# A change to a kernel

A Trainium2 kernel in raw Bass. Each change is traced through the code before it is run; then its result is given, and at the end why.

## The inputs

From the reference program:

~~~python
D_MODEL = 1024
BATCH = 1
SEQ = 512
DEPTH = 1
DEC_BATCH = 1
DEC_SEQ = 32
PAST_LEN = 1024
CHUNK = 64
Q_BLOCK = 128
ML_CHUNK = CHUNK
ML_HEADS = 4
ML_DK = 128
ML_DV = 128
SC_W = 512
CONV_W = 3
DA_HEADS = 4
DA_DQK = 64
DA_DV = 2 * DA_DQK
BR_W = 512
N_BRANCH = 3
D_FF = 2816
EPS = 1e-6
SPLIT_SIZES = (ML_HEADS * ML_DK, ML_HEADS * ML_DK, ML_HEADS * ML_DV, ML_HEADS * ML_DV, ML_HEADS, ML_HEADS,
               SC_W, SC_W, SC_W,
               DA_HEADS * 2 * DA_DQK, DA_HEADS * 2 * DA_DQK, DA_HEADS * DA_DV,
               N_BRANCH * D_MODEL)
IN_WIDTH = sum(SPLIT_SIZES)
kernel_name = "hybrid_mlstm_shortconv_diffattn_stream_step"
_drawn_inputs = setup_inputs
def setup_inputs(seed: int = 0) -> dict:
    key = jax.random.key(seed)
    ks = jax.random.split(key, 24)
    nrm = jax.random.normal
    f = jnp.float32
    return {
        "x_prompt": nrm(ks[0], (BATCH, SEQ, D_MODEL), f),
        "x_sample": nrm(ks[1], (DEC_BATCH, DEC_SEQ, D_MODEL), f),
        "cache_k": nrm(ks[2], (DEPTH, DEC_BATCH, PAST_LEN, DA_HEADS, 2 * DA_DQK), f),
        "cache_v": nrm(ks[3], (DEPTH, DEC_BATCH, PAST_LEN, DA_HEADS, DA_DV), f),
        "state_C": 0.1 * nrm(ks[4], (DEPTH, DEC_BATCH, ML_HEADS, ML_DK, ML_DV), f),
        "state_n": 0.1 * nrm(ks[5], (DEPTH, DEC_BATCH, ML_HEADS, ML_DK), f),
        "state_m": 0.5 * nrm(ks[6], (DEPTH, DEC_BATCH, ML_HEADS), f),
        "state_conv": nrm(ks[7], (DEPTH, DEC_BATCH, CONV_W - 1, SC_W), f),
        "state_ffn": nrm(ks[8], (DEPTH, DEC_BATCH, CONV_W - 1, 2 * D_FF), f),
        "norm1": 1.0 + 0.02 * nrm(ks[9], (DEPTH, D_MODEL), f),
        "w_in": nrm(ks[10], (DEPTH, D_MODEL, IN_WIDTH), f) * D_MODEL ** -0.5,
        "b_if": jnp.stack([0.1 * nrm(ks[11], (DEPTH, ML_HEADS), f),
                           3.0 + 0.1 * nrm(ks[12], (DEPTH, ML_HEADS), f)], axis=1),
        "ml_norm": 1.0 + 0.02 * nrm(ks[13], (DEPTH, ML_HEADS, ML_DV), f),
        "w_sc_conv": nrm(ks[14], (DEPTH, CONV_W, SC_W), f) * CONV_W ** -0.5,
        "da_lambda": 0.1 * nrm(ks[15], (DEPTH, 4, DA_DQK), f),
        "da_norm": 1.0 + 0.02 * nrm(ks[16], (DEPTH, DA_DV), f),
        "w_branch": nrm(ks[17], (DEPTH, N_BRANCH, BR_W, D_MODEL), f) * BR_W ** -0.5,
        "w_out": nrm(ks[18], (DEPTH, D_MODEL, D_MODEL), f) * D_MODEL ** -0.5,
        "norm2": 1.0 + 0.02 * nrm(ks[19], (DEPTH, D_MODEL), f),
        "w_up": nrm(ks[20], (DEPTH, D_MODEL, 2 * D_FF), f) * D_MODEL ** -0.5,
        "w_fconv": nrm(ks[21], (DEPTH, CONV_W, 2 * D_FF), f) * CONV_W ** -0.5,
        "w_down": nrm(ks[22], (DEPTH, D_FF, D_MODEL), f) * D_FF ** -0.5,
        "norm_f": 1.0 + 0.02 * nrm(ks[23], (D_MODEL,), f),
    }
def setup_inputs(seed=0):
    import zlib
    import numpy as np
    out = dict(_drawn_inputs(seed))
    spreads = {}
    factors = {'state_n': 3.988,
     'state_m': 3.271,
     'ml_norm': 8.0,
     'da_norm': 7.165,
     'norm2': 2.753,
     'norm_f': 2.909}
    for name, (base, spread) in spreads.items():
        noise = np.random.default_rng([zlib.crc32(name.encode()), seed]).standard_normal(out[name].shape)
        drawn = base * np.exp(spread * noise) if base else spread * noise
        out[name] = __import__('jax').numpy.asarray(drawn.astype(out[name].dtype))
    for name, factor in factors.items():
        out[name] = (out[name] * factor).astype(out[name].dtype)
    return out
~~~

## The kernel

This version passes the check below. Parts that the changes do not touch are left out, as marked.

~~~python
import concourse.bass as bass
from concourse import mybir
from contextlib import ExitStack
F32 = mybir.dt.float32
F32R = mybir.dt.float32r
ALU = mybir.AluOpType
ACT = mybir.ActivationFunctionType
AX = mybir.AxisListType
P = 128
DM = 1024
KD = DM // P
TP, TS, PAST = 512, 32, 1024
S0 = TP
T = S0 + TS
HALF = T // 2
CUT = HALF - TS
TW = T + 4
TILES = [(0, P), (P, P), (2 * P, P), (3 * P, P), (S0, TS)]
H = 4
BW = 512
DFF = 2816
JF = DFF // P
JU = 2 * JF
EPS = 1e-6
# ... lines 25 to 30 left out
W_IN_AT = dict(mq=0, mk=512, mv=1024, mo=1536, sb=2056, sc=2568, sx=3080, dq=3592, dk=4104, dv=4616)
GATES_AT, BRANCH_AT = 2048, 5128
# ... lines 33 to 40 left out
def streaming_encoder_step(nc, x_prompt, x_sample, cache_k, cache_v, state_C, state_n, state_m, state_conv,
# ... lines 42 to 45 left out
    ORDER, block_of = [], {}
    def add(kind, *a):
        block_of[(kind, *a)] = len(block_of)
        ORDER.append((kind, a, block_of[(kind, *a)]))
    def unit(kind, *a):
        ORDER.append((kind, a, None))
# ... lines 52 to 173 left out
    last = pairs[-1]
# ... lines 175 to 179 left out
    for j in range(KD):
        add("wo", j)
    unit("norm", 1)
    for j in range(0, JF, 2):
        for part in range(2):
# ... lines 185 to 205 stand in the diff
        if kind == "p":
            pair, w = a
            if w in (1, 6, 7, 4):
                count["act"] += 1
# ... lines 210 to 213 left out
        elif n is not None:
            e = "dve" if kind in BY_DVE else "act"
# ... lines 216 to 222 left out
        if kind in ("tok", "tokS") and a[0][0] == "mk":
            early[0] += 1
            return (4 + early[0] % 4,)
        if kind in ("tok", "tokS", "gtr"):
# ... lines 227 to 236 left out
    for kind, a, n in ORDER:
# ... lines 238 to 249 left out
    def units_of(kind, a):
# ... lines 251 to 254 left out
        if kind == "mk":
            return [((("mk", a[0] // 2), half), 0, KQ, P * (a[0] % 2)) for half in range(2)]
        if kind == "wo":
            return [(("wo", a[0] // 2, half), 0, KQ, P * (a[0] % 2)) for half in range(2)]
        if kind == "pr":
# ... lines 260 to 267 stand in the diff
    T_MAKES, t_no = {}, {}
    for kind, a, n in ORDER:
        us = units_of(kind, a) if n is not None else []
# ... lines 271 to 288 left out
    both = [q for q in pairs if ITEMS.index((q, 0)) % NRAW + 1 == ITEMS.index((q, 1)) % NRAW]
# ... lines 290 to 305 left out
    def tmp_user(key, sem_name, value, row=None, rows=1):
        if row is None:
            row = 2 * pair_turn[0]
            pair_turn[0] ^= 1
        tmp_row[key] = row
        tmp_before[key] = [holder[r] for r in range(row, row + rows) if holder[r]]
        for r in range(row, row + rows):
            holder[r] = (sem_name, value)
    n_y = n_x = 0
    y_no = {}
    for kind, a, n in ORDER:
        if kind in ("wo", "dn"):
            r = {"wo": 1, "dn": 2}[kind]
            if a[0] < KD - 1:
# ... lines 320 to 325 stand in the diff
            q = a[0]
            if q[0] in ("mo", "sb"):
                n_y += 1
                y_no[q] = n_y
                tmp_user(q, "y_split", n_y, rows=2)
            elif q[0] == "sx":
                n_x += 1
                tmp_user(q, "x_used", n_x, rows=2)
            elif q[0] == "gt0":
                tmp_user(q, "dve_drained", drained[block_of[("pr", 0, 2 * q[1] + 1)]][1], rows=2)
# ... lines 336 to 343 left out
    with ctx:
        def sem(name):
            return ctx.enter_context(nc.semaphore(name))
# ... lines 347 to 349 left out
        def place(name, shape, at=None, dt=F32):
# ... lines 351 to 362 left out
        D = ctx.enter_context(nc.psum_tensor("D", [P, 4, 512], F32))
        X = ctx.enter_context(nc.psum_tensor("X", [P, 4, 512], F32))
# ... lines 365 to 377 left out
        ident, mean_w = ident_r[:].bitcast(F32), mean_r[:].bitcast(F32)
# ... lines 379 to 386 left out
        m_half = place("m_half", [P, 1])
# ... lines 388 to 396 left out
        ssx = place("ssx", [P, 5])
# ... lines 398 to 400 left out
        def at(offset, name, shape, dt=F32):
# ... lines 402 to 407 left out
        diag = at(36352, "diag", [P, 5, P])
# ... lines 409 to 417 left out
        row = {nm: rows_t[:, i, :] for i, nm in enumerate(("lf", "ig", "cum", "m", "u", "g", "inter", "em"))}
# ... lines 419 to 458 left out
        H_AT = A_AT
        h_h = place("h_h", [P, KD, T], H_AT, F32R)
        h_l = place("h_l", [P, KD, T], H_AT + 4 * KD * T, F32R)
        X_AT = H_AT + 8 * KD * T
        xT = place("xT", [P, KD, T], X_AT)
# ... lines 464 to 468 left out
        GG_AT = TMP_AT + 8 * TW
        g_h = place("g_h", [P, JF, T], GG_AT, F32R)
        g_l = place("g_l", [P, JF, T], GG_AT + 4 * JF * T, F32R)
        ffn_last = place("ffn_last", [P, 2, 2, JU], GG_AT + 8 * JF * T)
        assert GG_AT + 8 * JF * T + 16 * JU <= nc.sbuf_top
        ssum = {1: at(80544, "ssum1", [P, T]), 2: place("ssum2", [P, T], H_AT)}
        rstd = [tmp[:, 0, 0:T], tmp[:, 1, 0:T]]
        Y_AT = H_AT + 2 * up32(4 * T)
        fst = place("fst", [P, 2, P], Y_AT)
        cst = place("cst", [16, P], Y_AT + 1024)
        yst = place("yst", [P, 4, DM], Y_AT + 1536)
        yst_s = place("yst_s", [TS, DM], Y_AT + 1536 + 16 * DM)
# ... lines 481 to 506 left out
        S = sems
        def wait_drained(eng, n):
            e, v = drained[n]
            eng.wait_ge(S[e + "_drained"], v)
# ... lines 511 to 513 left out
        def wait_tmp_free(eng, key):
            for name, v in tmp_before[key]:
                eng.wait_ge(S[name], v)
        def tmp_of(key):
            return tmp[:, tmp_row[key], 0:T]
# ... lines 519 to 522 left out
        def banks(n):
            if len(banks_of[n]) == 1:
                return bank(banks_of[n][0])
            lo = banks_of[n][0]
            return (D if lo < 4 else X)[:, lo % 4:lo % 4 + 2, :]
        def dbuf(n):
            return banks(n)[:, :, 0:HALF]
# ... lines 530 to 532 left out
        def dst_of(pair, blk, half):
            name, jj = pair
            cols = slice(HALF * half, HALF * half + HALF)
# ... lines 536 to 543 left out
        def two(ap):
            return ap.rearrange("p (a b) -> p a b", a=2)
# ... lines 546 to 558 left out
        def whole_view(g):
            what, k0, m, c0 = UNITS[g]
# ... lines 561 to 596 left out
        def _(sp):
            for c in range(4):
                sp.dma_start(x_t[:, c, :], x_prompt[0, P * c:P * c + P, :]).then_inc(x_in[c], 16)
            def small(dst, src):
                sp.dma_start(dst, src).then_inc(S["small_in"], 16)
# ... lines 602 to 614 left out
            for i, item in enumerate(ITEMS):
                if i >= NRAW:
                    wait_item_read(sp, ITEMS[i - NRAW])
                kind, rows, width = item[0], slice(0, BW), 2 * P
                if kind in pair_no or kind[0] == "mk":
                    (name, jj), k = item
                    at_col = (BRANCH_AT + DM * int(name[2]) if name[:2] == "gt" else W_IN_AT[name]) + 2 * P * jj
                    src, rows = w_in[0], slice(BW * k, BW * k + BW)
                elif kind == "pr":
                    src, at_col = w_branch[0, item[1]], 2 * P * item[2]
                elif kind == "wo":
                    src, at_col, rows = w_out[0], 2 * P * item[1], slice(BW * item[2], BW * item[2] + BW)
                elif kind == "up":
                    src, at_col = w_up[0], DFF * item[1] + 2 * P * item[2]
                    rows = slice(BW * item[3], BW * item[3] + BW)
                else:
                    src, at_col, width = w_down[0], P * item[1], P
                    rows = slice(DM * item[2], min(DM * item[2] + DM, DFF))
                sp.dma_start(slot_of(item), src[rows, at_col:at_col + width].rearrange("(k p) f -> p k f", p=P))\
                    .then_inc(raw_in[i % NRAW], 16)
# ... lines 635 to 640 stand in the diff
            sp.wait_ge(S["out_m"], 32)
            sp.wait_ge(S["out_C"], 64)
            sp.wait_ge(S["state_out"], 64)
        @block.gpsimd
        def _(pool):
            g = nc.gpsimd
            chain = [0]
            def link(ins):
                chain[0] += 1
                ins.then_inc(S["pool_chain"], 1)
                pool.wait_ge(S["pool_chain"], chain[0])
# ... lines 652 to 654 left out
            g.memset(mean_w, 1.0 / DM).then_inc(S["const_ready"], 1)
# ... lines 656 to 658 left out
            g.memset(ssx[:], 1.0).then_inc(S["const_ready"], 1)
# ... lines 660 to 665 left out
            g.memset(m_half[:], -0.5).then_inc(S["const_ready"], 1)
            def rstd_small(x, scale, out, done):
                link(g.tensor_scalar(x, x, 1.0 / P, EPS, ALU.mult, ALU.add))
                link(g.tensor_tensor(x, x, m_half[0:x.shape[0], 0:1].to_broadcast(list(x.shape)), ALU.pow))
                g.tensor_tensor(out, x, scale, ALU.mult).then_inc(S[done], 1)
# ... lines 671 to 677 left out
            for kind, a, n in ORDER:
# ... lines 679 to 689 left out
                        g.tensor_copy(ssum[r][:], tmp_of(("sq", r, 0))).then_inc(S["sq_added"], 1)
# ... lines 691 to 695 left out
                        g.tensor_tensor(ssum[r][:], ssum[r][:], tmp_of(("sq", r, a[0])), ALU.add)\
                            .then_inc(S["sq_added"], 1)
                elif kind == "ml" and a[0] == "kw":
                    u, c = a[1], ML_ORDER[a[1]]
                    L = TILES[c][1]
# ... lines 701 to 753 left out
                elif kind == "at" and a[0] == "yc":
# ... lines 755 to 757 left out
                    if u == 0:
                        src = y_tmp[:, 0, :].rearrange("p (h t) -> p h t", h=H)
                        yh, yl = yc_h[:, :, S0:T], yc_l[:, :, S0:T]
# ... lines 761 to 763 left out
                    link(g.tensor_copy(yh, src))
                    g.tensor_tensor(yl, src, yh.bitcast(F32), ALU.subtract).then_inc(S["yc_split"], 1)
                elif kind == "left" and a[0] == 3:
                    pool.wait_ge(S["al_ready"], LEFT_AT[S4])
                    g.memset(mv_tok[:, :, :, P:P + 1], 1.0).then_inc(S["const_ready"], 1)
                    pool.wait_ge(S["const_ready"], 7)
# ... lines 770 to 778 stand in the diff
                    m = up_index[a]
                    buf = ups[m % 2]
                    wait_drained(pool, n)
# ... lines 782 to 799 left out
        def _(act):
            sc = nc.scalar
            chain = [0]
            def link(ins):
                chain[0] += 1
                ins.then_inc(S["act_chain"], 1)
                act.wait_ge(S["act_chain"], chain[0])
            act.dma_start(x_s[0:TS, :], x_sample[0]).then_inc(S["xs_in"], 16)
            act.wait_ge(S["const_ready"], 6)
            sc.activation(kap[:], m_half[:], ACT.Square)
            for i, c in enumerate(X_ORDER):
                L = TILES[c][1]
# ... lines 812 to 814 left out
                sc.activation(tmp[0:L].rearrange("p a b -> p (a b)")[:, 0:DM],
                              x_t[:, c, :] if c < 4 else x_s[0:TS, :], ACT.Square, accum_out=ssx[0:L, c:c + 1]).then_inc(S["sq_x"], 1)
# ... lines 817 to 824 left out
            def split(g):
# ... lines 826 to 833 left out
                else:
                    sc.activation(split_view(w_h, g), whole_view(g), ACT.Copy).then_inc(S["wh_ready"], 1)
# ... lines 836 to 839 left out
            def high_g(j):
                act.wait_ge(S["g_ready"], j + 1)
                sc.activation(g_h[:, j, :], acc[0][:, j % 2, 0:T], ACT.Copy).then_inc(S["gh_ready"], 1)
            def square_block(r, j, n):
                wait_drained(act, n)
                wait_tmp_free(act, ("sq", r, j))
                sc.activation(tmp_of(("sq", r, j)), xT[:, j, :], ACT.Square).then_inc(S["sq_done"], 1)
            for kind, a, n in ORDER:
# ... lines 848 to 851 left out
                if kind == "rstd" or (kind == "norm" and a[0] == 1):
                    if kind == "rstd":
                        act.wait_ge(S["dense_done"], n + 1)
                        r, src, done = 0, banks(n), "act_drained"
# ... lines 856 to 859 left out
                    sc.activation(rstd[r][:, S0:T], src[:, 1, 0:TS], ACT.Copy, scale=float(DM)).then_inc(S[done], 1)
# ... lines 861 to 863 left out
                elif kind == "wo":
                    j = a[0]
                    wait_drained(act, n)
                    sc.activation(h_h[:, j, :], xT[:, j, :], ACT.Copy, scale=vec[:, KD + j:KD + j + 1])\
                        .then_inc(S["hh_act"], 1)
# ... lines 869 to 874 stand in the diff
                        act.wait_ge(S["f_ready"], j + 1)
                        sc.activation(left_of(a_h, j), two(f_x[:, j, :]), ACT.Copy).then_inc(S["ah_ready"], 1)
                        if j in (0, KQ - 1):
# ... lines 878 to 880 left out
                elif kind == "left":
# ... lines 882 to 887 left out
                    elif a[0] == 3:
                        act.wait_ge(S["dense_done"], block_of[("mk", 3)] + 1)
                        high_left(S4)
                elif kind == "if":
                    act.wait_ge(S["dense_done"], n + 1)
# ... lines 893 to 896 left out
                elif kind == "mk":
                    act.wait_ge(S["dense_done"], n + 1)
                    sc.activation(two(mkT[:, a[0], :]), dbuf(n), ACT.Copy, scale=P ** -0.5)\
                        .then_inc(S["act_drained"], 1)
                elif kind in ("tok", "tokS"):
                    name, j = a[0]
                    src = banks(n)
                    act.wait_ge(S["dense_done"], n + 1)
                    if kind == "tokS":
                        if name == "dk":
                            dst = k_out[0:TS, 4, :].rearrange("p (h d) -> p h d", h=2)
                        else:
                            dst = {"mk": mk_tok, "mv": mv_tok, "dv": dv_tok}[name][0:TS, 4, 2 * j:2 * j + 2, 0:P]
                        sc.activation(dst, src[0:TS, 0:2 * P].rearrange("p (h d) -> p h d", h=2), ACT.Copy)\
                            .then_inc(S["act_drained"], 1)
                    else:
                        if name == "dk":
                            if j == 2:
                                act.wait_ge(S["out_k"], 32)
                            dst = k_out[:, 0:4, P * (j % 2):P * (j % 2) + P]
# ... lines 917 to 931 stand in the diff
                    act.wait_ge(S["dense_done"], n + 1)
                    f_before = {("mv", 1): ("mv", 0), ("dv", 0): ("mv", 1), ("dv", 1): ("dv", 0)}.get(q)
                    if f_before:
                        i = (f_before[0], 2 * f_before[1])
                        last = {1: ("tok", i), 6: ("tok", (i[0], i[1] + 1))}.get(w, ("tokS", f_before))
                        act.wait_ge(S["dense_done"], block_of[last] + 1)
# ... lines 938 to 943 left out
                    if w == 1 and q == ("sc", 0):
                        act.wait_ge(S["dense_done"], block_of[("pr", 0, KD - 1)] + 1)
                    sc.activation(dst_of(q, blk, half), chain_bank(q, w), ACT.Copy, scale=scale_of(q))\
                        .then_inc(S["act_drained"], 1)
                elif kind == "post" and a[1] == "tanh":
                    wait_pair(act, a[0])
                    sc.activation(tmp_pair(a[0]), tmp_pair(a[0]), ACT.Tanh, scale=0.5).then_inc(S["tanh_done"], 1)
# ... lines 951 to 965 left out
                elif kind == "pr" and a == (2, 5):
                    act.wait_ge(S["dense_done"], n_of(pairs[-1], 3) + 1)
                    act.dma_start(xT[:], x_spill).then_inc(S["x_back"], 16)
                elif kind == "rows" and a[0] == 0:
                    wait_drained(act, block_of[("if",)])
# ... lines 971 to 986 left out
                elif kind == "ml" and a[0] in ("w", "sq", "hm"):
                    sub, u = a
                    c = ML_ORDER[u]
                    col, L = TILES[c]
# ... lines 991 to 1000 left out
                    elif sub == "sq":
                        act.wait_ge(S["ml_rd"], u + 1)
                        for h in range(H):
                            last = sc.activation(ml_junk[0:L, P * h:P * h + P],
                                                 X[0:L, h // 2, 129 * (h % 2):129 * (h % 2) + P], ACT.Square,
                                                 scale=rden[0:L, h:h + 1], accum_out=ssq[0:L, h:h + 1])
                        last.then_inc(S["ml_ssq"], 1)
                    else:
                        act.wait_ge(S["ml_ht"], u + 1)
                        for h in range(H):
                            last = sc.activation(mqT[:, h, col:col + L], X[:, 3, P * h:P * h + L], ACT.Copy,
                                                 scale=vec[:, 36 + h:37 + h])
# ... lines 1013 to 1090 left out
        def _(dve):
            v = nc.vector
            chain = [0]
            def link(ins):
                chain[0] += 1
                ins.then_inc(S["dve_chain"], 1)
                dve.wait_ge(S["dve_chain"], chain[0])
            def split(g):
# ... lines 1099 to 1101 left out
                if g == 0:
                    dve.wait_ge(S["gates_zeroed"], 1)
                    for at_col, col in ((0, 0), (32, H)):
                        cols = slice(at_col, at_col + H)
# ... lines 1106 to 1148 left out
            for kind, a, n in ORDER:
                B = banks(n) if n is not None and kind != "p" else None
# ... lines 1151 to 1159 left out
                elif kind == "lam":
                    dve.wait_ge(S["vec_ready"], 1)
                    n, B = block_of[("small",)], banks(block_of[("small",)])
# ... lines 1163 to 1174 left out
                elif kind == "xT":
                    dve.wait_ge(S["dense_done"], n + 1)
                    c, (col, L) = a[0], TILES[a[0]]
                    for what in ("copy", "diag") if c != X_ORDER[-1] else ("diag", "copy"):
                        if what == "copy":
                            v.tensor_copy(xT0[:, :, col:col + L].rearrange("p (a j) t -> p a j t", a=2),
                                          B.rearrange("p a (j t) -> p a j t", j=4)[:, :, :, 0:L])\
                                .then_inc(S["dve_drained"], 1)
                        else:
                            dve.wait_ge(S["rs_x"], X_ORDER.index(c) + 1)
                            v.tensor_scalar(diag[0:L, c, 0:L], ident[0:L, 0:L], ssx[0:L, c:c + 1], None, ALU.mult)\
                                .then_inc(S["diag_ready"], 1)
                elif kind == "norm" and a[0] == 0:
                    wait_drained(dve, block_of[("rstd",)])
# ... lines 1189 to 1193 left out
                    for j in range(KD):
                        v.scalar_tensor_tensor(out=f_x[:, j, :], in0=xT0[:, j, :], scalar=vec[:, j:j + 1],
                                               in1=rstd[0], op0=ALU.mult, op1=ALU.mult).then_inc(S["f_ready"], 1)
# ... lines 1197 to 1203 left out
                elif kind == "left":
# ... lines 1205 to 1216 left out
                        low_left(S1)
                        dve.wait_ge(S["s_ready"], 4)
                        low_left(S2)
                    elif a[0] == 2:
# ... lines 1221 to 1259 stand in the diff
                    wait_drained(dve, n_of(q, {2: 1, 3: 6}.get(w, 7)))
                    out, src = dst_of(q, *{2: (0, 0), 3: (1, 0)}.get(w, (1, 1))), chain_bank(q, w if w in (2, 3) else 5)
                    v.scalar_tensor_tensor(out=out, in0=src, scalar=scale_of(q), in1=out, op0=ALU.mult, op1=ALU.add)\
                        .then_inc(S["dve_drained"], 1)
                elif kind == "rows" and a[0] == 0:
                    wait_drained(dve, block_of[("xT", X_ORDER[-1])])
                    link(v.memset(row["em"], 1.0))
                    for col, _ in TILES:
                        last = v.memset(row["em"][:, col:col + 1], 0.0)
                    last.then_inc(S["rows_dve"], 1)
                elif kind == "rows" and a[0] == 1:
                    dve.wait_ge(S["rows_act"], 1)
                    wait_drained(dve, block_of[("if",)])
# ... lines 1273 to 1283 left out
                    v.tensor_tensor(row["u"], row["cum"], row["m"], ALU.subtract).then_inc(S["rows_dve"], 1)
# ... lines 1285 to 1288 left out
                elif kind == "gtr":
                    dve.wait_ge(S["dense_done"], n + 1)
# ... lines 1291 to 1293 left out
                    last.then_inc(S["dve_drained"], 1)
                elif kind == "ml" and a[0] in ("qi", "pt", "rd", "c", "hn"):
                    sub, u = a
                    c = ML_ORDER[u]
                    col, L = TILES[c]
# ... lines 1299 to 1433 left out
                elif kind == "up":
# ... lines 1435 to 1438 left out
                    dve.wait_ge(S["dense_done"], n + 1)
# ... lines 1440 to 1446 left out
                    last.then_inc(S["dve_drained"], 1)
# ... lines 1448 to 1450 left out
                    v.scalar_tensor_tensor(out=ac, in0=u[:, 0:T + 2], scalar=fcw[:, 0, jj:jj + 1], in1=ac,
                                           op0=ALU.mult, op1=ALU.add).then_inc(S["conv_done"], 1)
                    if part == 1:
                        s = acc[0][:, j % 2, :]
                        dve.wait_ge(S["th_ready"], j + 1)
                        v.scalar_tensor_tensor(out=s[:, 0:T + 2], in0=tmp[:, tmp_row[("up", j)], 0:T + 2],
                                               scalar=1.0, in1=s[:, 0:T + 2], op0=ALU.add, op1=ALU.mult)\
# ... lines 1458 to 1460 left out
                        v.tensor_tensor(s[:, 0:TP], s[:, 0:TP], ac[:, 0:TP], ALU.mult)
                        v.tensor_tensor(s[:, S0:T], s[:, TP + 2:T + 2], ac[:, TP + 2:T + 2], ALU.mult)\
                            .then_inc(S["g_ready"], 1)
                elif kind == "state":
                    dve.wait_ge(S["dense_done"], n + 1)
                    v.tensor_copy(fst[0:2 * JU], B[0:2 * JU, 0, 0:2 * P].rearrange("p (g f) -> p g f", g=2))\
                        .then_inc(S["cst_ready"], 1)
                    v.tensor_copy(cst[:], B[0:16, 1, 0:P]).then_inc(S["cst_ready"], 1)
                    v.memset(kap[:], 0.0).then_inc(S["dve_drained"], 1)
# ... lines 1470 to 1476 stand in the diff
                    pe.wait_ge(S["wl_ready"], g + 1)
                    wh, wl = split_view(w_h, g), split_view(w_l, g)
                    for only in ((0, 1),) if halves is None else ((h,) for h in halves):
                        for k in range(UNITS[g][2]):
                            if wait_k:
# ... lines 1482 to 1488 stand in the diff
                    last.then_inc(S["dense_done" if g == us[-1] else "part_used"], 1)
            def plain_product(n, wait_k=None):
                kx = 0
                for g in units(n):
# ... lines 1493 to 1503 left out
                    last.then_inc(S["dense_done" if g == units(n)[-1] else "part_used"], 1)
            def gates_and_first_key(n_if, n_mk):
# ... lines 1506 to 1512 left out
                for kx in range(KD + 1):
                    if kx < KD:
# ... lines 1515 to 1518 left out
                        if kx == KD - 1:
                            last.then_inc(S["dense_done"], 1)
                    if kx:
# ... lines 1522 to 1524 left out
                        if kx % KQ == 0:
                            last.then_inc(S["dense_done" if kx == KD else "part_used"], 1)
# ... lines 1527 to 1543 left out
            def mean_square(r, part, out):
                pe.wait_ge(S[("sq_added", "sq_done")[part]], (KD - 1 + part) * r)
                src = tmp_of(("sq", r, KD - 1)) if part else ssum[r][:]
                for c, (col, L) in enumerate(TILES):
                    last = t.matmul(out[0:L, c:c + 1], src[:, col:col + L], mean_w[:, 0:1], start=True, stop=True)
                last.then_inc(S["norm_mm"], 1)
            def spread_rstd(out, before, tiles):
                for i, c in enumerate(tiles):
                    L = TILES[c][1]
                    pe.wait_ge(S["diag_ready"], before + i + 1)
# ... lines 1554 to 1562 left out
            for kind, a, n in ORDER:
# ... lines 1564 to 1566 left out
                B = banks(n) if n is not None and kind != "p" else None
                if kind == "small":
# ... lines 1569 to 1572 left out
                    t.transpose(B[:, 1, 66:132], small_c[0:66, 1, :], ident[0:66, 0:66])\
                        .then_inc(S["dense_done"], 1)
                elif kind == "xT":
# ... lines 1576 to 1579 left out
                    src = x_t[:, c, :] if c < 4 else x_s[0:TS, :]
                    for j in range(KD):
                        last = t.transpose(B[:, j // 4, P * (j % 4):P * (j % 4) + L], src[:, P * j:P * j + P],
                                           ident[0:L, 0:L])
                    last.then_inc(S["dense_done"], 1)
                    turn_over((0, 0, 0, 1, 0)[X_ORDER.index(c)])
                elif kind == "rstd":
                    turn_over(3)
                    spread_rstd(B, 0, X_ORDER).then_inc(S["dense_done"], 1)
# ... lines 1589 to 1600 stand in the diff
                    plain_product(n)
                elif kind == "p":
                    strassen_product(n, *a)
                elif kind == "pr":
# ... lines 1605 to 1610 left out
                    product(n, (ya_h, yb_h, yc_h)[br], (ya_l, yb_l, yc_l)[br], halves=pr_banks[("pr", br, j)][1])
                elif kind == "wo":
                    product(n, mg_h, mg_l, (lambda k: pe.wait_ge(S["merged_split"], k + 1)) if a[0] == 0 else None)
                elif kind == "up":
                    product(n, h_h, h_l, wait_h() if a == (0, 0) else None)
                    if a == (0, 0):
# ... lines 1617 to 1622 stand in the diff
                        if name == "mk":
                            wait_drained(pe, block_of[("mk", j)])
                        else:
                            wait_pair(pe, (name, j // 2))
                        for c in range(4):
                            last = t.transpose(B[:, P * c:P * c + P], src_tok(name, j)[:, P * c:P * c + P], ident[:])
                    else:
                        for i in range(2):
                            last = t.transpose(B[0:TS, P * i:P * i + P], src_tok(name, 2 * j + i)[:, S0:T], ident[:])
                    last.then_inc(S["dense_done"], 1)
                elif kind == "gtr":
# ... lines 1634 to 1637 left out
                    last.then_inc(S["dense_done"], 1)
                elif kind == "ml" and a[0] in ("lw", "s", "n", "h"):
                    sub, u = a
                    c = ML_ORDER[u]
                    col, L = TILES[c]
# ... lines 1643 to 1722 left out
                elif kind == "at" and a[0] in ("s", "t", "o", "y"):
# ... lines 1724 to 1755 left out
                    elif sub == "o":
                        pe.wait_ge(S["at_wt"], u + 1)
                        if u == 0:
                            pe.wait_ge(S["cv_in"], 16)
                            wait_drained(pe, block_of[("tokS", ("dv", 1))])
# ... lines 1761 to 1772 left out
                    else:
                        pe.wait_ge(S["at_on"], u + 1)
                        pe.wait_ge(S["at_wt"], min(u + 2, 17))
                        t.transpose(X[:, 2, 0:P], on[:, u % 2, :], ident[:]).then_inc(S["at_ot"], 1)
                elif kind == "state":
                    pe.wait_ge(S["hist_ready"], JU)
                    for s in range(2):
                        t.transpose(B[0:2 * JU, 0, P * s:P * s + P], ffn_last[:, s].rearrange("p r j -> p (r j)"),
# ... lines 1781 to 1794 stand in the diff
_OUTS = [(1, TP, DM), (1, TS, DM),
         (1, 1, TP, 4, 128), (1, 1, TP, 4, 128), (1, 1, 4, 128, 128), (1, 1, 4, 128), (1, 1, 4), (1, 1, 2, 512),
         (1, 1, 2, 2 * DFF),
         (1, 1, TS, 4, 128), (1, 1, TS, 4, 128), (1, 1, 4, 128, 128), (1, 1, 4, 128), (1, 1, 4), (1, 1, 2, 512),
# ... lines 1799 to 1809 left out
    for i, shape in enumerate(_OUTS):
# ... lines 1811 to 1814 left out
~~~

## The check

Each version is built for the chip and then run in the instruction-level simulator with its race detector on. The run must end, and the outputs must be finite and agree with the reference within bounds. A version can fail by a data race, a semaphore race, a deadlock, NaN or inf, wrong values, a read of memory that it has not written, or a refusal by the build. The simulator fills memory that was never written with NaN and refuses most reads of bytes that still belong to an earlier tile.

## Change 1, to the kernel above

~~~diff
--- before.py
+++ after.py
@@ -185,21 +185,35 @@
             add("up", j, part)
             add("up", j + 1, part)
     unit("last_g")
-    for j in range(KD):
+    for j in range(KD - 2):
         add("dn", j)
         if j == 1:
             add("state")
         if j >= 1:
             unit("yT", j - 1)
-    unit("mean")
-    unit("yT", KD - 1)
-    unit("norm", 2)
-    unit("scale")
+    add("dnh", KD - 2, 0)
+    unit("yT", KD - 3)
+    add("dnh", KD - 1, 0)
+    unit("yTh", KD - 2, 0)
+    add("dnh", KD - 2, 1)
+    unit("mean", 0)
+    unit("yTh", KD - 1, 0)
+    unit("scale", 0)
+    add("dnh", KD - 1, 1)
+    unit("yTh", KD - 2, 1)
+    unit("mean", 1)
+    unit("yTh", KD - 1, 1)
+    unit("mean", 2)
+    unit("scale", 1)
+    y_event = {("yTh", KD - 2, 0): KD - 2, ("yTh", KD - 1, 0): KD - 1, ("yTh", KD - 2, 1): KD, ("yTh", KD - 1, 1): KD + 1}
+    y_event.update({("yT", j): j for j in range(KD - 2)})
+    HALF_TILES = ((0, 1), (2, 3, 4))
+    half_no = {(KD - 2, 0): 1, (KD - 1, 0): 2, (KD - 2, 1): 3, (KD - 1, 1): 4}
     up_index = {a: m for m, a in enumerate(a for kind, a, _ in ORDER if kind == "up")}
     j_of, part_of = [a[0] for a in up_index], [a[1] for a in up_index]
     def n_of(pair, w):
         return block_of[("p", pair, w)]
-    BY_DVE = {"small", "xT", "gtr", "pr", "wo", "up", "dn", "state"}
+    BY_DVE = {"small", "xT", "gtr", "pr", "wo", "up", "dn", "dnh", "state"}
     drained, count = {}, {"act": 0, "dve": 0}
     merged_at = {q: max(n_of(q, 5), n_of(q, 7)) for q in pairs}
     for kind, a, n in ORDER:
@@ -260,8 +274,9 @@
             return [(("pr", a[0], a[1] // 2), 0, KQ, P * (a[1] % 2))]
         if kind == "up":
             return [(("up", a[1], a[0] // 2, half), 0, KQ, P * (a[0] % 2)) for half in range(2)]
-        if kind == "dn":
-            return [(("dn", a[0], third), k, m, 0) for third, k, m in ((0, 0, 4), (0, 4, 4), (1, 0, 4), (1, 4, 4),
+        if kind in ("dn", "dnh"):
+            again = (1,) if kind == "dnh" and a[1] else ()
+            return [(("dn", a[0], third, *again), k, m, 0) for third, k, m in ((0, 0, 4), (0, 4, 4), (1, 0, 4), (1, 4, 4),
                                                                       (2, 0, 3), (2, 3, 3))]
         return []
     UNITS, ITEMS, first_unit, unit_used, n_used, item_last = [], [], {}, [], 0, {}
@@ -320,6 +335,8 @@
                 tmp_user(("sq", r, a[0]), "sq_added", (KD - 1) * (r - 1) + a[0] + 1, row=a[0] % 2)
             else:
                 tmp_user(("sq", r, a[0]), "norm_mm", 2 * r, row=a[0] % 2)
+        elif kind == "dnh" and a[1] == 0:
+            tmp_user(("sq", 2, a[0]), "norm_mm", 4, row=a[0] % 2)
         elif kind == "norm" and a[0] == 1:
             tmp_user(("rstd", 1), "dve_drained", drained[block_of[("up", JF - 1, 1)]][1], row=1)
         elif kind == "p" and a[1] == 1:
@@ -635,6 +652,8 @@
             for c in range(3):
                 sp.wait_ge(S["y_dve"], c + 1)
                 sp.dma_start(y_p[0, P * c:P * c + P, :], yst[:, c, :]).then_inc(S["y_out"], 16)
+            sp.wait_ge(S["y_dve"], 4)
+            sp.dma_start(y_s[0], yst_s[0:TS, :]).then_inc(S["y_out"], 16)
             sp.wait_ge(S["y_out"], 5 * 16)
             sp.wait_ge(S["out_k"], 64)
             sp.wait_ge(S["out_v"], 64)
@@ -770,9 +789,13 @@
                     g.memset(ui_r[64:P].bitcast(F32), 0.0).then_inc(S["ui_zeroed"], 1)
                     pool.wait_ge(S["ui_zeroed"], 1)
                 elif kind == "norm" and a[0]:
-                    pool.wait_ge(S["rs_sum"], a[0])
+                    pool.wait_ge(S["rs_sum"], 1)
                     g.tensor_tensor(ssx[:], ssx[:], m_half[:].to_broadcast([P, 5]), ALU.pow)\
                         .then_inc(S["rs_ready"], 1)
+                elif kind == "mean" and a[0] != 1:
+                    pool.wait_ge(S["rs_sum"], 2 + a[0] // 2)
+                    s = ssx[:, 0:2] if a[0] == 0 else ssx[:, 2:5]
+                    g.tensor_tensor(s, s, m_half[:].to_broadcast(list(s.shape)), ALU.pow).then_inc(S["rs_ready"], 1)
                 elif kind == "up":
                     j, part = a
                     jj = j + JF * part
@@ -869,6 +892,11 @@
                     square_block(1, j, n)
                 elif kind == "dn":
                     square_block(2, a[0], n)
+                elif kind == "dnh":
+                    j, cols = a[0], slice(HALF * a[1], HALF * a[1] + HALF)
+                    wait_drained(act, n)
+                    wait_tmp_free(act, ("sq", 2, j))
+                    sc.activation(tmp_of(("sq", 2, j))[:, cols], xT[:, j, cols], ACT.Square).then_inc(S["sq_done"], 1)
                 elif kind == "norm" and a[0] == 0:
                     split(0)
                     for j in range(KD):
@@ -917,15 +945,12 @@
                         else:
                             dst = {"mk": mk_tok, "mv": mv_tok, "dv": dv_tok}[name][:, 0:4, j, 0:P]
                         sc.activation(dst, src.rearrange("p (c f) -> p c f", c=4), ACT.Copy).then_inc(S["act_drained"], 1)
-                elif kind == "scale":
-                    act.wait_ge(S["rs_ready"], 2)
-                    act.wait_ge(S["y_copied"], KD)
+                elif kind == "scale" and a[0] == 1:
+                    act.wait_ge(S["rs_ready"], 3)
+                    act.wait_ge(S["y_copied"], KD + 2)
                     sc.activation(yst[:, 3, :], yst[:, 3, :], ACT.Copy, scale=ssx[:, 3:4]).then_inc(S["y_act"], 1)
                     act.wait_ge(S["y_act"], 1)
                     act.dma_start(y_p[0, 3 * P:4 * P, :], yst[:, 3, :]).then_inc(S["y_out"], 16)
-                    sc.activation(yst_s[0:TS], yst_s[0:TS], ACT.Copy, scale=ssx[0:TS, 4:5]).then_inc(S["y_act"], 1)
-                    act.wait_ge(S["y_act"], 2)
-                    act.dma_start(y_s[0], yst_s[0:TS, :]).then_inc(S["y_out"], 16)
                 elif kind == "p" and a[1] in (1, 6, 7, 4):
                     q, w = a
                     blk, half = {1: (0, 0), 6: (1, 0), 7: (1, 1), 4: (0, 1)}[w]
@@ -1221,39 +1246,57 @@
                         low_left(S3)
                     else:
                         low_left(S4)
-                elif kind in ("norm", "mean"):
-                    r = 2 if kind == "mean" else a[0]
-                    M = X[:, 0:2] if r == 1 else dbuf(block_of[("dn", KD - 2)])
-                    if kind == "mean" or r == 1:
-                        dve.wait_ge(S["norm_mm"], 2 * r - 1)
-                        v.tensor_scalar(ssx[:, 0:4], M[:, 0, 0:4], EPS, None, ALU.add)
-                        link(v.tensor_scalar(ssx[0:TS, 4:5], M[0:TS, 0, 4:5], EPS, None, ALU.add))
-                    if kind == "norm":
-                        dve.wait_ge(S["norm_mm"], 2 * r)
-                        v.tensor_tensor(ssx[:, 0:4], ssx[:, 0:4], M[:, 1, 0:4], ALU.add)
-                        v.tensor_tensor(ssx[0:TS, 4:5], ssx[0:TS, 4:5], M[0:TS, 1, 4:5], ALU.add)\
-                            .then_inc(S["rs_sum"], 1)
-                    if r == 1:
-                        dve.wait_ge(S["rs_ready"], 1)
-                        for c, (_, L) in enumerate(TILES):
-                            v.tensor_scalar(diag[0:L, c, 0:L], ident[0:L, 0:L], ssx[0:L, c:c + 1], None, ALU.mult)\
-                                .then_inc(S["diag_ready"], 1)
+                elif kind == "norm":
+                    M = X[:, 0:2]
+                    dve.wait_ge(S["norm_mm"], 1)
+                    v.tensor_scalar(ssx[:, 0:4], M[:, 0, 0:4], EPS, None, ALU.add)
+                    link(v.tensor_scalar(ssx[0:TS, 4:5], M[0:TS, 0, 4:5], EPS, None, ALU.add))
+                    dve.wait_ge(S["norm_mm"], 2)
+                    v.tensor_tensor(ssx[:, 0:4], ssx[:, 0:4], M[:, 1, 0:4], ALU.add)
+                    v.tensor_tensor(ssx[0:TS, 4:5], ssx[0:TS, 4:5], M[0:TS, 1, 4:5], ALU.add)\
+                        .then_inc(S["rs_sum"], 1)
+                    dve.wait_ge(S["rs_ready"], 1)
+                    for c, (_, L) in enumerate(TILES):
+                        v.tensor_scalar(diag[0:L, c, 0:L], ident[0:L, 0:L], ssx[0:L, c:c + 1], None, ALU.mult)\
+                            .then_inc(S["diag_ready"], 1)
+                elif kind == "mean" and a[0] == 0:
+                    dve.wait_ge(S["norm_mm"], 3)
+                    v.tensor_scalar(ssx[:, 0:2], D[:, 1, 0:2], EPS, None, ALU.add).then_inc(S["rs_sum"], 1)
+                elif kind == "mean" and a[0] == 1:
+                    dve.wait_ge(S["norm_mm"], 4)
+                    v.tensor_scalar(ssx[:, 2:4], D[:, 3, 2:4], EPS, None, ALU.add)
+                    link(v.tensor_scalar(ssx[0:TS, 4:5], D[0:TS, 3, 4:5], EPS, None, ALU.add))
+                elif kind == "mean":
+                    dve.wait_ge(S["norm_mm"], 5)
+                    v.tensor_tensor(ssx[:, 2:4], ssx[:, 2:4], D[:, 1, 2:4], ALU.add)
+                    v.tensor_tensor(ssx[0:TS, 4:5], ssx[0:TS, 4:5], D[0:TS, 1, 4:5], ALU.add).then_inc(S["rs_sum"], 1)
                 elif kind == "scale":
-                    dve.wait_ge(S["rs_ready"], 2)
-                    dve.wait_ge(S["y_copied"], KD)
-                    for c in range(3):
+                    dve.wait_ge(S["rs_ready"], 2 + a[0])
+                    dve.wait_ge(S["y_copied"], KD + 2 * a[0])
+                    for c in (0, 1) if a[0] == 0 else (2,):
                         v.tensor_scalar(yst[:, c, :], yst[:, c, :], ssx[:, c:c + 1], None, ALU.mult)\
                             .then_inc(S["y_dve"], 1)
-                elif kind == "yT":
+                    if a[0]:
+                        v.tensor_scalar(yst_s[0:TS], yst_s[0:TS], ssx[0:TS, 4:5], None, ALU.mult).then_inc(S["y_dve"], 1)
+                elif kind in ("yT", "yTh"):
                     j, x = a[0], 2 * (a[0] % 2)
-                    dve.wait_ge(S["y_tr"], j + 1)
+                    dve.wait_ge(S["y_tr"], y_event[(kind, *a)] + 1)
                     if j == 0:
                         dve.wait_ge(S["norm_f_in"], 16)
                     w = norm_f_t[:, P * j:P * j + P]
-                    v.tensor_tensor(yst[:, :, P * j:P * j + P], X[:, x, :].rearrange("p (c f) -> p c f", c=4),
-                                    w.unsqueeze(1).to_broadcast([P, 4, P]), ALU.mult)
-                    v.tensor_tensor(yst_s[0:TS, P * j:P * j + P], X[0:TS, x + 1, 0:P], w[0:TS], ALU.mult)\
-                        .then_inc(S["y_copied"], 1)
+                    tiles = range(5) if kind == "yT" else HALF_TILES[a[1]]
+                    c0, c1 = tiles[0], min(tiles[-1] + 1, 4)
+                    last = v.tensor_tensor(yst[:, c0:c1, P * j:P * j + P],
+                                           X[:, x, P * c0:P * c1].rearrange("p (c f) -> p c f", f=P),
+                                           w.unsqueeze(1).to_broadcast([P, c1 - c0, P]), ALU.mult)
+                    if 4 in tiles:
+                        last = v.tensor_tensor(yst_s[0:TS, P * j:P * j + P], X[0:TS, x + 1, 0:P], w[0:TS], ALU.mult)
+                    last.then_inc(S["y_copied"], 1)
+                elif kind == "dnh":
+                    dve.wait_ge(S["dense_done"], n + 1)
+                    o = two(xT[:, a[0], :])[:, a[1], :]
+                    v.scalar_tensor_tensor(out=o, in0=B[:, 0, 0:HALF], scalar=0.5, in1=o, op0=ALU.mult, op1=ALU.add)\
+                        .then_inc(S["dve_drained"], 1)
                 elif kind == "p" and (a[1] in (2, 3) or n == merged_at[a[0]]):
                     q, w = a
                     dve.wait_ge(S["dense_done"], n + 1)
@@ -1470,7 +1513,7 @@
         @block.tensor
         def _(pe):
             t = nc.tensor
-            def product(n, x_h, x_l, wait_k=None, halves=None):
+            def product(n, x_h, x_l, wait_k=None, halves=None, at_bank=None):
                 us, kx = units(n), 0
                 kall = sum(UNITS[g][2] for g in us)
                 for g in us:
@@ -1482,7 +1525,7 @@
                                 wait_k(kx + k)
                             for i, (w, x) in enumerate(((wh, x_h), (wh, x_l), (wl, x_h))):
                                 for half in only:
-                                    last = t.matmul(banks(n)[:, half, 0:HALF], w[:, k, :],
+                                    last = t.matmul(banks(n)[:, half if at_bank is None else at_bank, 0:HALF], w[:, k, :],
                                                     x[:, kx + k, HALF * half:HALF * half + HALF],
                                                     start=kx + k == 0 and i == 0, stop=kx + k == kall - 1 and i == 2)
                     kx += UNITS[g][2]
@@ -1589,12 +1632,17 @@
                     for m in waits_of[block_of[("if",)]]:
                         wait_drained(pe, m)
                     turn_over(9, banks(block_of[("if",)])[:, 0, :])
-                elif kind == "norm":
-                    if a[0] == 2:
-                        mean_square(2, 1, banks(block_of[("dn", KD - 2)])[:, 1, 0:5])
                 elif kind == "mean":
-                    wait_drained(pe, block_of[("dn", KD - 2)])
-                    mean_square(2, 0, banks(block_of[("dn", KD - 2)])[:, 0, 0:5])
+                    pe.wait_ge(S["sq_added"], KD - 1 + KD - 2)
+                    pe.wait_ge(S["sq_done"], KD + KD - 2 + 2 + (a[0] + 1 if a[0] else 0) - (a[0] > 0))
+                    out = D[:, (1, 3, 1)[a[0]], :]
+                    for c in HALF_TILES[min(a[0], 1)]:
+                        col, L = TILES[c]
+                        for i in ((0, 1, 2), (0, 1), (2,))[a[0]]:
+                            source = (ssum[2][:], tmp_of(("sq", 2, KD - 2)), tmp_of(("sq", 2, KD - 1)))[i]
+                            last = t.matmul(out[0:L, c:c + 1], source[:, col:col + L], mean_w[:, 0:1],
+                                            start=i in (0, 2 * (a[0] // 2)), stop=i == (2, 1, 2)[a[0]])
+                    last.then_inc(S["norm_mm"], 1)
                 elif kind == "mk" and a[0] == 0:
                     gates_and_first_key(block_of[("if",)], n)
                 elif kind == "mk":
@@ -1617,6 +1665,8 @@
                         spread_rstd(X[:, 2:4, :], 5, range(5)).then_inc(S["rstd_mm"], 1)
                 elif kind == "dn":
                     product(n, g_h, g_l, (lambda k: pe.wait_ge(S["gl_ready"], k + 1)) if a[0] == 0 else None)
+                elif kind == "dnh":
+                    product(n, g_h, g_l, halves=(a[1],), at_bank=0)
                 elif kind in ("tok", "tokS"):
                     name, j = a[0]
                     if kind == "tok":
@@ -1781,14 +1831,16 @@
                                     ident[:])
                     t.transpose(B[0:16, 1, 0:P], conv_last[:].rearrange("p s r j -> p (s r j)"), ident[:])\
                         .then_inc(S["dense_done"], 1)
-                elif kind == "yT":
-                    j, x = a[0], 2 * (a[0] % 2)
-                    wait_drained(pe, block_of[("dn", j)])
-                    if j >= 2:
-                        pe.wait_ge(S["y_copied"], j - 1)
-                    for c in range(4):
-                        t.transpose(X[:, x, P * c:P * c + P], xT[:, j, P * c:P * c + P], ident[:])
-                    t.transpose(X[0:TS, x + 1, 0:P], xT[:, j, S0:T], ident[:]).then_inc(S["y_tr"], 1)
+                elif kind in ("yT", "yTh"):
+                    j, x, e = a[0], 2 * (a[0] % 2), y_event[(kind, *a)]
+                    wait_drained(pe, block_of[("dn" if kind == "yT" else "dnh", *a)])
+                    if e >= 2:
+                        pe.wait_ge(S["y_copied"], e - 1)
+                    for c in range(5) if kind == "yT" else HALF_TILES[a[1]]:
+                        col, L = TILES[c]
+                        last = t.transpose(X[:, x, P * c:P * c + P] if c < 4 else X[0:TS, x + 1, 0:P],
+                                           xT[:, j, col:col + L], ident[:])
+                    last.then_inc(S["y_tr"], 1)
 _INS = ["x_prompt", "x_sample", "cache_k", "cache_v", "state_C", "state_n", "state_m", "state_conv", "state_ffn",
         "norm1", "w_in", "b_if", "ml_norm", "w_sc_conv", "da_lambda", "da_norm", "w_branch", "w_out", "norm2",
         "w_up", "w_fconv", "w_down", "norm_f"]
~~~

### Trace

**Step 1. Hunks in order.**
- Order: `dn` 6 and 7 become `dnh(j, half)`; `norm 2` goes; `mean` has three parts, `scale` two; `y_event`, `HALF_TILES` and `half_no` are added; `BY_DVE` gains `dnh`.
- `units_of`: second halves get a fourth key element `1`, so their weights are loaded again.
- `tmp_user`: `dnh(j,0)` takes row `j % 2`.
- SP: stores `y_s` after `y_dve` 4.
- Pool: `rs_sum` waits 1, 2, 3; pow on `ssx` slices.
- ACT: half squares into `tmp`; `scale 1` keeps only prompt tile 3.
- DVE: `norm`, three `mean` parts (D banks 1, 3, 1), `scale`, `yTh`, `dnh`.
- PE: `at_bank`, `mean`, `dnh`, `yTh`.

**Step 2. The order by hand.** KD is 8. The tail is dn5, yT4, dnh60, yT5, dnh70, yTh60, dnh61, mean0, yTh70, scale0, dnh71, yTh61, mean1, yTh71, mean2, scale1 (two digits are block and half). `y_event` gives yT0..5 the numbers 0..5, then yTh60=6, yTh70=7, yTh61=8, yTh71=9. PE and DVE both meet them in that order, so `y_tr` and `y_copied` count 1 to 10.

**Step 3. Do column halves and token tiles agree?** T is 544 and HALF is 272. Half 0 writes columns 0..271; tiles 0 and 1 read 0..255. Tile 2 reads 256..383, which straddles both halves. yTh61 waits for dnh61 drained, which on the same DVE counter follows dnh60. PE's yTh60 transposes 0..255 of block 6; DVE's later write to block 6 covers only 272..543. No overlap remains.

**Step 4. Transpose banks.** `x` is 0 for j=6 and 2 for j=7. Event 6 waits `y_copied` 5, so event 4, the last user of X0/X1, is copied. Event 7 waits 6 (event 5, X2/X3). Event 8 waits 7, the copy of event 6 from X0; event 9 waits 8, event 7 from X2. Each PE rewrite follows the DVE read of that bank.

On DVE, `range(5)` gives c0=0, c1=min(5,4)=4; the halves give 0..2 and 2..4, plus the sample tile in the second. Input `X[:, x, 0:256]` as [P,2,P] matches `w` broadcast to [P,2,P]. One PSUM input is used.

**Step 5. The half product.** `halves=(a[1],)` gives `only=(half,)`. The output is `banks(n)[:, 0, 0:272]` and x columns start at 272·half. `start` is true only for the first k with i=0, `stop` at k=21 with i=2, since the units sum to 4+4+4+4+3+3=22. DVE reads the same `B[:, 0, 0:HALF]` and adds 0.5 times it into the matching [P,272] half. The factor 0.5 agrees with `(tanh + 1)·s·ac` with no other halving printed.

Which pair `dnh` gets is decided in lines left out (216 to 249). The old `dbuf(block_of[("dn", KD - 2)])` shows a two-bank pair for `dn`.

**Step 6. Reloaded weights.** Items are `("dn", 6, third)` and `("dn", 6, third, 1)`, distinct, so `ITEMS` holds both. SP's last branch uses `item[1]` and `item[2]` only: rows 0..1023, 1024..2047, 2048..2815, width 128. Key length four already occurs for `up`. `slot_of` and most of `whole_view` are left out.

**Step 7. Squares and tmp rows.** `sq_done`: eight for `wo`, six for dn0..5, then 60→15, 70→16, 61→17, 71→18. The PE expression gives 16 for mean0, 16+2-1=17 for mean1, 16+3-1=18 for mean2. `sq_added`: 7 for `wo` plus 6 gives 13, the waited number.

Row 0 for block 6 waits for dn4's addition (12), row 1 for block 7 waits for 13. The second half reuses the same key: it writes columns 272..543 while mean0 may read 0..255. mean1 reads `ssum` and block 6 for tiles 2..4 after 17; mean2 reads block 7 after 18. Every byte is written first.

**Step 8. Accumulation flags.** mean0: per tile i=0,1,2, start at 0, stop at 2. mean1: i=0,1, start at 0, stop at 1. mean2: i=2 alone, `start` is `2 in (0, 2)`, true, stop true. The PSUM page of the Trainium skill says a starting matmul clears the written bits of its whole bank, not the data. Groups are consecutive, none stays open across another, and columns 0..1 of D1 keep their data. The sums cover blocks 0..5, 6 and 7 once each; EPS enters once per column.

**Step 9. Can the hard-coded D banks collide?** The PSUM page of the Trainium skill makes any two engines on one bank and quadrant at once an error. With D pairs, dnh uses D0 or D2, while means use D1 and D3. Before mean0, PE waited in yT5 for dn5 drained, and DVE drains come in counter order, so old readers of D1 and D3 have ended.

Does mean2 write D1 while DVE still reads it in mean0? mean2 waits `sq_done` 18, so ACT saw dnh71 drained; that DVE instruction follows scale0, which waited `rs_ready` 2; Pool gives that after `rs_sum` 2, the completion of mean0's read. The chain is explicit.

**Step 10. `ssx` and its counts.** `norm_mm`: two from norm1, then 3, 4, 5, matching the DVE waits. `rs_sum` becomes 1, 2, 3; Pool waits 1, `2+0`, `2+1`. `rs_ready` is waited as 1, 2, 3. Pool's pow on columns 0..1 may run beside mean1's writes to 2..4: disjoint bytes. mean1's `link` waits on its second operation before mean2 rereads; the first was issued earlier on the FIFO queue and is eight lines of results in the same pipe, as in the removed `mean`/`norm 2` pair. Column 4 above partition 31 was memset to 1.0 and only powered since, so it stays finite.

Pool touches no PSUM; DVE reads at most one PSUM tensor.

**Step 11. Scaling and stores.** scale0 waits `y_copied` 8: blocks 0..5 in full and tiles 0, 1 of 6 and 7, all of `yst[:, 0:2]`. scale1 waits 10. `y_dve` becomes 1, 2, then 3 for tile 2 and 4 for `yst_s`; SP waits each. `y_out` is 4 from SP and 1 from ACT, 80 in all, the number waited. ACT's `y_act` needs only 1.

**Step 12. Could the queues block?** DVE at mean0 needs PE's mean0, which needs dnh61's weights and squares 60 and 70; their DVE parts all precede mean0. DVE at scale0 needs only Pool. dnh71 needs new splits, whose placement is left out, but no printed wait closes a cycle.

**Step 13. Weighing.** No printed line yields a fault. The riskiest access is mean2's rewrite of D1, closed by the `rs_ready` wait in scale0 before dnh71 drains. The remaining doubt is in unseen bank choice and unit bookkeeping for `dnh`. The forecast is a pass.

Verdict before the run: it passes the check (chance of passing: 80 in 100).

### Result

The version passed the check.

## Why change 1 passed

A near version failed with a data race:

~~~text
PsumBankConflict: PSUM bank conflict (core 0): DVE READ(D) and the earlier PE WRITE(D) both use PSUM bank 3, partitions 0-31, and nothing orders them: the earlier instruction is PE instruction #7525 and engine DVE is only synchronized with PE instructions through #7520.
Prior Instruction I-15704 :  PE Matmult out=[dt.float32@D_set+1544:[[2048, 128], [1, 1]]] in=[dt.float32@mean_w_58_set:[[128, 128], [1, 1]], dt.float32@tmp_85_set+932:[[2192, 128], [1, 128]]] start_tensor_calc=True stop_tensor_calc=True tile_size=(128, 128) tile_position=(0, 0) 
[cut]
~~~

From that version to this one:

~~~diff
--- before.py
+++ after.py
@@ -1269,6 +1269,6 @@
                 elif kind == "mean":
                     dve.wait_ge(S["norm_mm"], 5)
-                    v.tensor_tensor(ssx[:, 2:4], ssx[:, 2:4], D[:, 3, 7:9], ALU.add)
-                    v.tensor_tensor(ssx[0:TS, 4:5], ssx[0:TS, 4:5], D[0:TS, 3, 9:10], ALU.add).then_inc(S["rs_sum"], 1)
+                    v.tensor_tensor(ssx[:, 2:4], ssx[:, 2:4], D[:, 1, 2:4], ALU.add)
+                    v.tensor_tensor(ssx[0:TS, 4:5], ssx[0:TS, 4:5], D[0:TS, 1, 4:5], ALU.add).then_inc(S["rs_sum"], 1)
                 elif kind == "scale":
                     dve.wait_ge(S["rs_ready"], 2 + a[0])
@@ -1636,11 +1636,10 @@
                     pe.wait_ge(S["sq_added"], KD - 1 + KD - 2)
                     pe.wait_ge(S["sq_done"], KD + KD - 2 + 2 + (a[0] + 1 if a[0] else 0) - (a[0] > 0))
-                    out = D[:, 1 if a[0] == 0 else 3, :]
+                    out = D[:, (1, 3, 1)[a[0]], :]
                     for c in HALF_TILES[min(a[0], 1)]:
                         col, L = TILES[c]
                         for i in ((0, 1, 2), (0, 1), (2,))[a[0]]:
                             source = (ssum[2][:], tmp_of(("sq", 2, KD - 2)), tmp_of(("sq", 2, KD - 1)))[i]
-                            at_col = c + 5 * (a[0] // 2)
-                            last = t.matmul(out[0:L, at_col:at_col + 1], source[:, col:col + L], mean_w[:, 0:1],
+                            last = t.matmul(out[0:L, c:c + 1], source[:, col:col + L], mean_w[:, 0:1],
                                             start=i in (0, 2 * (a[0] // 2)), stop=i == (2, 1, 2)[a[0]])
                     last.then_inc(S["norm_mm"], 1)
~~~

The weak place is the third mean product: PE writes it while DVE may still be reading an earlier one. The line that keeps it right is `out = D[:, (1, 3, 1)[a[0]], :]`. It puts the third product in D bank 1, away from bank 3, which DVE reads in `mean` 1.

The old reader of bank 1, DVE in `mean` 0, has finished. PE's third product waits for `sq_done` 18. ACT gives that only after `dnh` (7, 1) is drained, and that DVE work follows `scale` 0, whose `rs_ready` 2 wait needs the `rs_sum` increment of `mean` 0's read.

The near version used bank 3 for both later products, the third at columns 7 to 9. Its PE write `D_set+1544` is 3·512 + 8, so column 8: prompt tile 3 of the third product. Its source `tmp_85_set+932` is 548 + 384, row 1, which is block 7. Instruction #7520 fits `mean` 1's last matmul: three transposes and tile 2 then lead to #7525. The DVE read is likely `mean` 1's read of bank 3. PE did not wait for it before #7525.

The rule is in the Trainium skill's PSUM page and in the message: two engines may not use one bank and quadrant at once, even in different columns.

The trace in hindsight. The forecast was right. Step 9 decided it: it found the chain through `sq_done` 18, `dnh` (7, 1) and `rs_ready` 2 that orders the rewrite of bank 1.

False: step 10, "is eight lines of results in the same pipe": that operation writes `ssx[:, 2:4]`, two columns per partition; the linked operation and `yTh` (7, 1) stand between it and the reread.

False: step 10, "Pool's pow on columns 0..1 may run beside mean1's writes to 2..4": on DVE `scale` 0 comes before `mean` 1 and waits for `rs_ready` 2, which that pow gives when it ends, so the two cannot overlap.

False: step 12, "DVE at scale0 needs only Pool": it also waits for `y_copied` 8, which DVE itself reaches at `yTh` (7, 0).

Steps 5, 6, 9 and 12 rested partly on left-out lines: the `dnh` bank choice, `slot_of`, `whole_view` and the placement of the splits. The pass settles these doubts for the simulator; behaviour on the chip is not run.

To carry over. When a reduction is cut into parts that reuse PSUM, trace for each PE write which engine last read that bank and whether a wait orders that read first; separate columns of one bank do not help.
